# A change to a kernel

A Trainium2 kernel in raw Bass. Each change is traced through the code before it is run; then its result is given, and at the end why.

## The inputs

From the reference program:

~~~python
D_MODEL = 1024
BATCH = 1
SEQ = 512
DEPTH = 1
MEM_LEN = 256
N_HEADS_MLA = 8
QK_NOPE_DIM = 64
QK_ROPE_DIM = 32
QK_HEAD_DIM = QK_NOPE_DIM + QK_ROPE_DIM
V_HEAD_DIM = 64
Q_LORA_RANK = 3 * D_MODEL // 8
KV_LORA_RANK = D_MODEL // 4
MLA_WIDTH = N_HEADS_MLA * V_HEAD_DIM
CONV_WIDTH = D_MODEL // 2
CONV_K = 3
N_HEADS_MEM = 4
MEM_HEAD_DIM = 128
MEM_WIDTH = N_HEADS_MEM * MEM_HEAD_DIM
N_BRANCH = 3
ROPE_BASE = 10000.0
Q_BLOCK = 128
EPS = 1e-6
IN_SIZES = (Q_LORA_RANK, KV_LORA_RANK, QK_ROPE_DIM,
            CONV_WIDTH, CONV_WIDTH, CONV_WIDTH,
            MEM_WIDTH,
            MLA_WIDTH, CONV_WIDTH, MEM_WIDTH,
            N_BRANCH * D_MODEL)
IN_WIDTH = sum(IN_SIZES)
HEAD_DIM = 64
N_FOX_HEADS = 8
N_DIL_HEADS = 8
FOX_WIDTH = N_FOX_HEADS * HEAD_DIM
DIL_WIDTH = N_DIL_HEADS * HEAD_DIM
MIX_WIDTH = FOX_WIDTH + DIL_WIDTH
IN_WIDTH_2 = 3 * FOX_WIDTH + N_FOX_HEADS + 3 * DIL_WIDTH
DILATION_PATTERNS = ((128, 1), (512, 4), (2048, 16))
RMS_EPS = 1e-6
def setup_inputs(seed=0):
    out = dict(first_inputs(seed))
    for name, value in second_inputs(seed + 1).items():
        if name != "x":
            out[name + "_2"] = value
    return out
def setup_inputs(seed=0):
    import zlib
    import numpy as np
    out = dict(_drawn_inputs(seed))
    spreads = {}
    factors = {'q_norm_g': 5.464,
     'kv_norm_g': 4.503,
     'q_head_g': 5.471,
     'k_head_g': 5.435,
     'mem_norm_g': 4.305,
     'mem_q_g': 5.167,
     'mem_k_g': 5.284,
     'conv_b': 3.089,
     'norm1_g_2': 4.041,
     'b_forget_2': 50.408,
     'norm2_g_2': 2.898}
    for name, (base, spread) in spreads.items():
        noise = np.random.default_rng([zlib.crc32(name.encode()), seed]).standard_normal(out[name].shape)
        drawn = base * np.exp(spread * noise) if base else spread * noise
        out[name] = __import__('jax').numpy.asarray(drawn.astype(out[name].dtype))
    for name, factor in factors.items():
        out[name] = (out[name] * factor).astype(out[name].dtype)
    return out
~~~

## The kernel

This version passes the check below. Parts that the changes do not touch are left out, as marked.

~~~python
from contextlib import ExitStack
import numpy as np
import concourse.bass as bass
from concourse import mybir
F32 = mybir.dt.float32
F32R = mybir.dt.float32r
BF16 = mybir.dt.bfloat16
U32 = mybir.dt.uint32
I32 = mybir.dt.int32
ALU = mybir.AluOpType
ACT = mybir.ActivationFunctionType
AX = mybir.AxisListType
P = 128
D = 1024
KD = D // P
T = 512
TB = T // P
# ... lines 18 to 20 left out
QL, KVL = 3, 2
NOPE, ROPE = 64, 32
QKD = NOPE + ROPE
HALF = ROPE // 2
DH = 64
MEM_HEADS = 4
# ... lines 27 to 33 stand in the diff
BIG = 3.0e38
COLS = {}
_n = 0
for _name, _k in (("norm", 8), ("qn", 3), ("kvn", 2), ("qh", 1), ("kh", 1), ("cw", 12), ("cb", 4), ("memn", 8),
# ... lines 38 to 40 left out
NCOLS = _n
CN = {}
# ... lines 43 to 48 left out
NKEEP = CN["msf"]
LOADS = []
PROJ = []
STEPS = []
TEMPS = {}
POST_OF = []
def build_schedule():
# ... lines 56 to 60 left out
    def proj(kind, i, loads, temp=False):
# ... lines 62 to 74 left out
    def tile(kind, i, k, m, temp=False):
# ... lines 76 to 96 left out
    L = load("uv", 0, KVL * 512)
    for tb in range(TB):
# ... lines 99 to 101 left out
        for _ in range(k):
# ... lines 103 to 152 left out
    for tb in range(MB):
# ... lines 154 to 223 left out
                    qk2(j // 2 + 2, 0)
                STEPS.append(("M", a + 1))
# ... lines 226 to 233 stand in the diff
    if key == "mem":
        return KD, D, MEM
# ... lines 236 to 244 left out
def program(nc, t_in, out):
    build_schedule()
    ctx = ExitStack()
    with ctx:
        def sem(name):
            return ctx.enter_context(nc.semaphore(name))
        SB = 52480
        LOW = 2 * KD * T + NKEEP + NCOLS + NCOLS % 2 + 960 + 3 * T
        def place(name, off, shape, dt):
            with nc.sbuf_tensor(name + "_before", [P, off], F32) if off else ExitStack():
                with nc.sbuf_tensor(name, [P] + shape, dt) as buffer:
# ... lines 256 to 264 stand in the diff
        hT = region(4096, 4096, KD)
        o = 8192
# ... lines 267 to 277 left out
        lists = region(o, 3 * T, 3)
# ... lines 279 to 283 left out
        NE = 6
# ... lines 285 to 295 left out
        vA_off = o
        o += 4096
        oT = region(o, 12 * T, 12)
        oT_off = o
        o += 12 * T
        R1 = o
# ... lines 302 to 329 left out
        assert o <= SB, o
        yT = region(R1, 4096, KD)
        Q2 = region(R1 + 4096, 4 * T, 4)
# ... lines 333 to 367 stand in the diff
        ident = const[:, CN["ident"]:CN["ident"] + P]
        negid = const[:, CN["negid"]:CN["negid"] + P]
        ones = const[:, CN["ones"]:CN["ones"] + P]
        rot = const[:, CN["rot"]:CN["rot"] + P]
        iota = const[:, CN["iota"]:CN["iota"] + P]
# ... lines 373 to 375 left out
        bank = [ctx.enter_context(nc.psum_tensor(f"bank{i}", [P, T], F32)) for i in range(8)]
        pj = [bank[0], bank[1]]
# ... lines 378 to 383 stand in the diff
        s_const = sem("constants_loaded")
        s_raw = sem("masks_loaded")
# ... lines 386 to 391 left out
        s_proj = sem("projections_done")
        s_evac = sem("projections_evacuated")
# ... lines 394 to 399 left out
        s_norm = sem("norm_steps_done")
# ... lines 401 to 408 left out
        s_O = sem("head_outputs_done")
# ... lines 410 to 413 left out
        s_rc = sem("scalar_chain")
        s_sk = sem("subkeys_loaded")
# ... lines 416 to 422 stand in the diff
        s_ltc = sem("lists_copied")
        s_hx = sem("residual_transposed")
        s_hxc = sem("residual_copied")
# ... lines 426 to 433 stand in the diff
        s_gelu = sem("gelu_done")
        s_act = sem("gated_done")
        s_ahi = sem("gated_high_parts")
        s_alo = sem("gated_low_parts")
        s_uhi = sem("u_high_parts")
        s_ulo = sem("u_low_parts")
        s_vhi = sem("v_high_parts")
        s_vlo = sem("v_low_parts")
        s_hh = sem("h_high_parts")
        s_hl = sem("h_low_parts")
        s_eo = sem("expert_outputs_done")
# ... lines 445 to 449 left out
        NORMS = [s[1] for s in STEPS if s[0] == "norm"]
        norm_no = {k: i + 1 for i, k in enumerate(NORMS)}
# ... lines 452 to 455 left out
        pi = {(k, i): n for n, (k, i, _) in enumerate(PROJ)}
# ... lines 457 to 473 left out
        t_no = {s: i + 1 for i, s in enumerate(x for x in tiles if x[0] == "T")}
# ... lines 475 to 478 left out
        O_no = {s[1]: i + 1 for i, s in enumerate(x for x in STEPS if x[0] == "O")}
        post_no = {s[1:3]: s[4] for s in STEPS if s[0] == "post"}
        last_use = {}
        for n, (_, _, loads) in enumerate(PROJ):
            for L in loads:
                last_use[L] = n
        def n_keys(a):
            return MB if HEADS <= a < 12 else TB
        def q0(a, kb):
            return kb * P if a >= 12 else 0
# ... lines 489 to 494 stand in the diff
            sp.dma_start(xT, t_in["xT"]).then_inc(s_x, 16)
            sp.dma_start(cols, t_in["cols"]).then_inc(s_par, 16)
            sp.dma_start(const, t_in["const"][:, 0:NKEEP]).then_inc(s_const, 16)
            def weights(L):
                kind, i, n = LOADS[L]
                if L >= NW:
                    sp.wait_ge(s_proj, last_use[L - NW] + 1)
                sp.dma_start(ring[:, L % NW, 0:n], t_in[kind][i]).then_inc(s_w[L % NW], 16)
            for L in range(len(LOADS)):
                weights(L)
                if L == NW - 1:
                    sp.dma_start(craw, t_in["const"][:, NKEEP:NCONST]).then_inc(s_raw, 16)
                    sp.dma_start(pos_i[NOPE:QKD, :], t_in["pos"].to_broadcast([ROPE, T])).then_inc(s_pos, 16)
# ... lines 508 to 535 stand in the diff
                             .rearrange("p k n -> p (k n)")).then_inc(s_out, 16)
            sp.wait_ge(s_out, 16 * TB)
        @block.gpsimd
        def _(pool):
# ... lines 540 to 544 left out
            pool.wait_ge(s_O, 12)
# ... lines 546 to 563 left out
            def low_u(e, slot):
                pool.wait_ge(s_uhi, e + 1)
                nc.gpsimd.tensor_tensor(U2[:, slot % 2, 1].rearrange("p k e -> p (k e)"), UR[:, slot, :],
                                        U2[:, slot % 2, 0].rearrange("p k e -> p (k e)").bitcast(F32),
                                        ALU.subtract).then_inc(s_ulo, 1)
            def low_v(e, slot):
# ... lines 570 to 585 stand in the diff
            def need_aux(i):
                if i >= 2:
                    pe.wait_ge(s_auxfree[i % 2], i // 2)
            def proj(n):
                kind, i, loads = PROJ[n]
                if n >= 2:
                    pe.wait_ge(s_evac, n - 1)
                for L in loads:
                    pe.wait_ge(s_w[L % NW], 16 * (L // NW + 1))
                ps = pj[n % 2]
# ... lines 596 to 601 left out
                def tok(lhs, nk, chunk):
                    for k in range(nk):
                        L = loads[k // chunk]
# ... lines 605 to 729 left out
            def PV(a, kb):
# ... lines 731 to 755 left out
                mm(ob[:, c0:T], v, rhs, start=(kb == 0), stop=(kb == nk - 1)).then_inc(s_PV, 1)
            pe.wait_ge(s_const, 16)
            for s in STEPS:
# ... lines 759 to 768 left out
                elif s[0] == "T":
# ... lines 770 to 802 stand in the diff
                        last = nc.tensor.transpose(bank[2 * tb + dh][:, k * P:(k + 1) * P],
# ... lines 804 to 821 stand in the diff
                for k in range(KD):
                    for w, x in ((0, hh), (0, hl), (1, hh)):
                        last = mm(bank[slot % 2][:, :], U2[:, slot % 2, w, k, :], x[:, k, :],
                                  start=(k == 0 and x is hh and w == 0), stop=(k == KD - 1 and w == 1))
                last.then_inc(s_hid, 1)
            def outputs(g, half):
                pe.wait_ge(s_vlo, g * 2 + 2)
                pe.wait_ge(s_alo, g * 2 + 2)
                for u in range(8):
                    tb, dh = u // 2, u % 2
                    at_least(pe, s_ea, g * 8 + (u - 3))
                    for e in (2 * half, 2 * half + 1):
                        for wa, wv in ((0, 0), (0, 1), (1, 0)):
                            last = mm(bank[2 + u % 4][:, :], A2[:, e, wa, tb * P:(tb + 1) * P],
# ... lines 836 to 855 stand in the diff
            A = nc.scalar.activation
            chain = [0]
            def link(ins):
                chain[0] += 1
                ins.then_inc(s_rc, 1)
                act.wait_ge(s_rc, chain[0])
            def cast():
              act.wait_ge(s_raw, 16)
              act.wait_ge(s_const, 16)
              for dst, name, n in ((msf, "msf", 128), (mtf, "mtf", 128), (msd, "msd", 512), (mtd, "mtd", 512),
                                 (cnt, "cnt", 512)):
                c = CN[name] - NKEEP
                nc.scalar.copy(dst, craw[:, c:c + n]).then_inc(s_cast, 1)
              nc.scalar.copy(idb, ident).then_inc(s_cast, 1)
            def evac(n):
                kind, i, _ = PROJ[n]
                act.wait_ge(s_proj, n + 1)
                ps = pj[n % 2]
# ... lines 874 to 901 left out
                elif kind in ("uv", "v2"):
# ... lines 903 to 909 left out
                    nc.scalar.copy(V[:, i % TB, 1:HEADS:2, DH:P], src[:, 1:HEADS:2, :]).then_inc(s_evac, 1)
                elif kind == "gate":
                    A(memgate[:, i - 4, :], ps[:, :], ACT.Silu).then_inc(s_evac, 1)
                elif kind == "qm":
                    nc.scalar.copy(mq[:, i, :], ps[:, :]).then_inc(s_evac, 1)
                elif kind == "mk":
                    nc.scalar.copy(mkT[:, i, :], ps[:, 0:MEM]).then_inc(s_evac, 1)
                elif kind == "mv":
                    nc.scalar.copy(mv[:, i, :], ps[:, :]).then_inc(s_evac, 1)
                elif kind == "qk2":
# ... lines 920 to 922 left out
                    dst = (Q2, K2)[s]
                    scale = (DH ** -0.5, 1.0)[s]
                    for u in range(2):
                        ins = A(dst[0:DH, (2 * p + u) % 4, :], ps[u * DH:(u + 1) * DH, :], ACT.Copy, scale=scale)
# ... lines 927 to 933 stand in the diff
                    act.wait_ge(s_aux, auxi[("norm", key)] + 1)
                else:
                    act.wait_ge(s_squsd, j + 1 - sum(1 for k in sq0 if sq0[k] + norm_shape(k)[0] - 1 <= j))
            def norm(key):
# ... lines 938 to 999 left out
            def T_(a, kb):
# ... lines 1001 to 1005 left out
                n = tile_no[("T", a, kb)]
                A(PT[:, kb, c0:T], scb[n % 3][:, c0:T], ACT.Exp, scale=scale).then_inc(s_P, 1)
            def forget(n):
                act.wait_ge(s_fmag, 1)
                link(A(zsm[0:8, 1, :], zsm[0:8, 1, :], ACT.Exp))
                A(zsm[0:8, 1, :], zsm[0:8, 1, :], ACT.Ln, bias=1.0).then_inc(s_fch, 1)
            for s in STEPS:
# ... lines 1013 to 1022 left out
                elif s[0] == "T":
# ... lines 1024 to 1089 stand in the diff
                  scale=D ** -0.5, accum_out=fss[:, tb:tb + 1]).then_inc(s_fsq, 1)
                act.wait_ge(s_fsq, 3 * tb + 1)
                A(fss[:, 4 + tb:5 + tb], fss[:, tb:tb + 1], ACT.Ln, bias=col("eps")).then_inc(s_fsq, 1)
                act.wait_ge(s_fsq, 3 * tb + 2)
                A(fss[:, 8 + tb:9 + tb], fss[:, 4 + tb:5 + tb], ACT.Exp, scale=-0.5).then_inc(s_fsq, 1)
        @block.vector
        def _(dve):
            V = nc.vector
            chain = [0]
            def link(ins):
                chain[0] += 1
                ins.then_inc(s_d, 1)
                dve.wait_ge(s_d, chain[0])
            ended = {}
            def end(ins, s, name):
                ended[name] = (s, ended.pop(name, (s, 0))[1] + 1)
                ins.then_inc(s, 1)
# ... lines 1107 to 1191 left out
                    end(V.tensor_tensor(oT[:, a, :], ob[:, :], dtmp, ALU.mult), s_O, "s_O")
# ... lines 1193 to 1199 left out
            def post(kind, i, ns):
# ... lines 1201 to 1233 left out
                else:
# ... lines 1235 to 1238 left out
                    V.scalar_tensor_tensor(z1, z, 0.0, z0, ALU.min, ALU.subtract).then_inc(s_fmag, 1)
                    dve.wait_ge(s_fch, 1)
                    link(V.scalar_tensor_tensor(z0, z, 0.0, z1, ALU.min, ALU.subtract))
# ... lines 1242 to 1249 stand in the diff
                elif s[0] == "rope_tables":
                    rope_tables()
                elif s[0] == "rope":
                    rope(s[1], s[2])
# ... lines 1254 to 1256 left out
                    count(s[1], s[2])
                elif s[0] == "O":
# ... lines 1259 to 1282 stand in the diff
                link(V.tensor_tensor(c4, tvh[:, :, 0, :].unsqueeze(3).to_broadcast([P, 8, 16, 16]),
                                     tvh[:, :, 1, :].unsqueeze(2).to_broadcast([P, 8, 16, 16]), ALU.add))
                link(V.tensor_copy(tif, ti.rearrange("p h k -> p (h k)")))
                for h in range(8):
                    ins = V.max(cs[:, h, 0:8], ch[:, h, :])
                link(ins)
                for h in range(8):
                    ins = V.max_index(ci[:, h, 0:8], cs[:, h, 0:8], ch[:, h, :])
                link(ins)
                for h in range(8):
                    ins = V.match_replace(ch[:, h, :], cs[:, h, 0:8], ch[:, h, :], -BIG)
                link(ins)
                for h in range(8):
                    ins = V.max(cs[:, h, 8:16], ch[:, h, :])
                link(ins)
                for h in range(8):
                    ins = V.max_index(ci[:, h, 8:16], cs[:, h, 8:16], ch[:, h, :])
# ... lines 1300 to 1305 left out
                for w in range(2):
# ... lines 1307 to 1314 left out
                    link(V.tensor_tensor(q3, cbf[:, w, :].unsqueeze(2).to_broadcast([P, P, 16]),
                                         iota16.unsqueeze(1).to_broadcast([P, P, 16]), ALU.is_equal))
                    link(V.tensor_tensor(q4, q4, tf.unsqueeze(2).to_broadcast([P, 8, 16, 16]), ALU.mult))
                    link(V.tensor_reduce(sel[:, w, :], q3, AX.X, ALU.add))
                dve.wait_ge(s_ex, tb + 1)
                link(V.tensor_reduce(es[:, 0:8], e3, AX.X, ALU.add))
# ... lines 1321 to 1368 stand in the diff
                dve.wait_ge(s_fsq, 3 * (tb + 1))
                row = xT[:, 2 * tb:2 * tb + 2, :].rearrange("p k n -> p (k n)")
                V.scalar_tensor_tensor(row, row, fss[:, 8 + tb:9 + tb], gf, ALU.mult, ALU.mult).then_inc(s_fin, 1)
def _tiles(np_, w, cols_per_tile):
    K, F = w.shape
    t = w.reshape(K // 128, 128, F // cols_per_tile, cols_per_tile).transpose(2, 1, 0, 3)
    return np_.ascontiguousarray(t).reshape(F // cols_per_tile, 128, -1)
def _rows(np_, w, per):
    K, F = w.shape
# ... lines 1378 to 1393 left out
    iota = np_.broadcast_to(np_.arange(128, dtype=f), (128, 128))
# ... lines 1395 to 1412 left out
    at = _np.cumsum([0, 384, 256, 32, 512, 512, 512, 512, 512, 512, 512, 3072])
# ... lines 1414 to 1456 left out
    feed, t_in = {}, {}
# ... lines 1458 to 1460 left out
        t_in[name] = nc.dram_tensor(f"in_{name}", x.shape, _mybir.dt.from_np(x.dtype), kind="ExternalInput").ap()
# ... lines 1462 to 1465 left out
~~~

## The check

Each version is built for the chip and then run in the instruction-level simulator with its race detector on. The run must end, and the outputs must be finite and agree with the reference within bounds. A version can fail by a data race, a semaphore race, a deadlock, NaN or inf, wrong values, a read of memory that it has not written, or a refusal by the build. The simulator fills memory that was never written with NaN and refuses most reads of bytes that still belong to an earlier tile. The race detector takes semaphore waits and drains, with what follows from them, as order. Queue order serves between TensorE's matmuls and transposes, except in the row-tile case below; on another engine it does not order a compute instruction's write after an earlier compute instruction's read, whatever the distance. It also counts as data races, when nothing orders them, two engines on one PSUM bank and 32-partition quadrant, reads included; two matmuls from different row tiles of one tiling mode into one bank and quadrant; and two Pool instructions in which different Q7 cores both read or both write the same 16 partitions, the cores being counted from each operand's start partition. A wait on an engine's compute instruction covers its earlier compute instructions. Most reads of SBUF or PSUM bytes last written under another tensor's name are refused, padding included.

## Change 1, to the kernel above

~~~diff
--- before.py
+++ after.py
@@ -27,7 +27,9 @@
 EPS = 1e-6
 ATT2 = 16
 TOPK = 16
-NG = 64
+NT = 128
+NS = 64
+NG = NT - NS
 PEER_HEADS = 8
 NKEYS = 128
 NEG = -1e30
@@ -226,8 +228,12 @@
     for f in range(KD):
         post("res2", f, [tile("wo2", f, KD, P, True)])
     STEPS.append(("norm", "h2"))
+    STEPS.append(("high_h",))
     for i in range(2 * PEER_HEADS):
         tile("wq", i, KD, P)
+        if i:
+            STEPS.append(("keys", i - 1))
+    STEPS.append(("keys", 2 * PEER_HEADS - 1))
 def norm_shape(key):
     if key in ("x", "x2", "h2"):
         return KD, D, T
@@ -256,9 +262,12 @@
                     return buffer
         low = place("low", 0, [LOW], F32)
         blocks = place("blocks", LOW, [SB - LOW], F32)
-        dense = place("dense", LOW, [14352], F32)
+        TAIL = LOW + 16384 + 4096
+        staged = place("staged", LOW, [16384], F32)
+        v_raw = place("v_raw", LOW + 12288, [4, D], F32)
+        tail = place("tail", TAIL, [SB - TAIL], F32)
         def region(off, n, k=None, of=None):
-            at, base = (of, LOW) if of is not None else (low, 0) if off < LOW else (blocks, LOW)
+            at, base = of or ((low, 0) if off < LOW else (blocks, LOW))
             v = at[:, off - base:off - base + n]
             return v if k is None else v.rearrange("p (k n) -> p k n", k=k)
         xT = region(0, 4096, KD)
@@ -333,35 +342,37 @@
         K2 = region(R1 + 4096 + 4 * T, 4 * T, 4)
         VB = region(R1 + 8192, 4096).rearrange("p (t h d) -> p t h d", t=TB, h=HEADS)
         assert R1 + 12288 <= o - (T + 2) - 3 * T - 8 - T
-        pq = region(R1, 16 * T, 16)
-        sk = region(R1 + 8192, 2048, 16)
-        sc = region(vA_off, 4096, 2)
-        tk = oT_off
-        cand = region(tk, 2048)
-        eq = region(tk + 2048, 2048)
-        tv = region(tk + 4096, 256, 16)
-        ti = region(tk + 4352, 256, 16).bitcast(U32)
-        tif = region(tk + 4608, 256)
-        cs = region(tk + 4864, 128, 8)
-        ci = region(tk + 4992, 128, 8).bitcast(U32)
-        ca = region(tk + 5120, 128).bitcast(U32)
-        cbf = region(tk + 5248, 256, 2)
-        sel = region(tk + 5504, 384, 3)
-        ee = region(tk + 5888, 128)
-        es = region(tk + 6016, 16)
-        stage = region(LOW, 2 * 16384).rearrange("p (s i t) -> p s i t", s=2, i=P)
-        ohring = region(LOW + 32768, 2 * 2 * 4 * P).rearrange("p (s w u i) -> p s w u i", s=2, w=2, u=4)
-        UR = region(LOW, 4 * 1024, 4, dense)
-        VR = region(LOW + 4096, 4 * 1024, 4, dense)
-        GR = region(LOW + 8192, 4 * T, 4, dense)
-        AF = region(LOW + 10240, 4 * T, 4, dense)
-        gf = region(LOW + 12288, D, None, dense)
-        fsq = region(LOW + 13312, D, None, dense)
-        fss = region(LOW + 14336, 16, None, dense)
-        U2 = place("u_split", LOW + 14352, [2, 2, KD, P], F32R)
-        V2 = place("v_split", LOW + 14352 + 4096, [4, 2, D], F32R)
-        A2 = place("a_split", LOW + 14352 + 12288, [4, 2, T], F32R)
-        hh = place("h_high", LOW + 32768 + 2048, [KD, T], F32R)
+        def rt(off, n, k=None):
+            return region(TAIL + off, n, k, (tail, TAIL))
+        UR = rt(0, 4 * 1024, 4)
+        AF = rt(8192, 4 * T, 4)
+        pq = AF
+        GR = rt(10240, 4 * T, 4)
+        ohring = rt(10240, 2 * 2 * 4 * P).rearrange("p (s w u i) -> p s w u i", s=2, w=2, u=4)
+        sk = rt(12288, 2048, 16)
+        cand = rt(12288, 2048)
+        sc = rt(14336, 4 * T, 4)
+        eq = rt(14336, 2048)
+        gf = rt(12288, D)
+        fsq = rt(13312, D)
+        fss = rt(14336, 16)
+        tva = rt(16384, 1024, 4).rearrange("p t (h k) -> p t h k", h=16)
+        tia = rt(17408, 1024, 4).rearrange("p t (h k) -> p t h k", h=16).bitcast(U32)
+        tif = rt(18432, 256)
+        cs = rt(18688, 128, 8)
+        ci = rt(18816, 128, 8).bitcast(U32)
+        ca = rt(18944, 128).bitcast(U32)
+        cbf = rt(19072, 256, 2)
+        sel = rt(19328, 384, 3)
+        ee = rt(19712, 128)
+        es = rt(19840, 16)
+        assert TAIL + 19856 <= SB
+        stage = staged[:, :].rearrange("p (i t) -> p i t", i=P)
+        VR = v_raw
+        U2 = place("u_split", TAIL + 4096, [2, 2, KD, P], F32R)
+        V2 = place("v_split", LOW, [4, 2, D], F32R)
+        A2 = place("a_split", LOW + 8192, [4, 2, T], F32R)
+        hh = place("h_high", LOW + 16384, [KD, T], F32R)
         hl = place("h_low", 4096, [KD, T], F32R)
         craw = region(oT_off, NCONST - NKEEP)
         pos_i = ebuf[:, 0, :].bitcast(I32)
@@ -378,6 +389,7 @@
         ax = [bank[2], bank[7]]
         scb = [bank[3], bank[4], bank[5]]
         ob = bank[6]
+        kept = nc.dram_tensor("kept_hidden", (NS, P, T), F32, kind="Internal").ap()
         gates = nc.dram_tensor("gates", (NKEYS, P, T), F32, kind="Internal").ap()
         s_x = sem("x_loaded")
         s_par = sem("params_loaded")
@@ -416,7 +428,10 @@
         s_cos = sem("angles_ready")
         s_qs = sem("key_scores_done")
         s_qe = sem("key_scores_copied")
+        s_half = sem("halves_sorted")
         s_tk = sem("topk_blocks_done")
+        s_kept = [sem(f"hidden_kept_slot{i}") for i in range(4)]
+        s_h = [sem(f"hidden_back_{i}") for i in range(2)]
         s_sm = sem("rank_differences_ready")
         s_ex = sem("rank_exponentials_done")
         s_lt = sem("lists_transposed")
@@ -426,8 +441,8 @@
         s_oh = sem("onehots_ready")
         s_gm = [sem(f"gate_groups_done_bank{i}") for i in range(2)]
         s_ge = [sem(f"gate_groups_copied_bank{i}") for i in range(2)]
-        s_gst = [sem(f"gates_stored_stage{i}") for i in range(2)]
-        s_u = [sem(f"u_tiles_{i}") for i in range(2)]
+        s_gst = sem("gates_stored")
+        s_u = [sem(f"u_tile_in_slot{i}") for i in range(4)]
         s_v = [sem(f"v_tiles_{i}") for i in range(2)]
         s_g = [sem(f"g_tiles_{i}") for i in range(2)]
         s_hid = sem("hidden_done")
@@ -489,6 +504,15 @@
         def at_least(eng, sem, value):
             if not isinstance(value, int) or value > 0:
                 eng.wait_ge(sem, value)
+        def rounds(eng, n, body, first=False, last=False):
+            a, b = int(first), n - int(last)
+            if first:
+                body(0, False)
+            if b > a:
+                with eng.Fori(a, b) as it:
+                    body(it, False)
+            if last:
+                body(n - 1, True)
         block = ctx.enter_context(nc.Block())
         @block.sync
         def _(sp):
@@ -508,28 +532,55 @@
                     sp.dma_start(memT, t_in["memT"]).then_inc(s_mem, 16)
             sp.wait_ge(s_O, len(O_no))
             sp.dma_start(sk, t_in["sk"]).then_inc(s_sk, 16)
+            def load_u(e, slot):
+                at_least(sp, s_ulo, e - 3)
+                sp.dma_start(UR[:, slot, :], t_in["uT"][bass.ds(e, 1)].rearrange("s p n -> p (s n)"))\
+                    .then_inc(s_u[slot], 16)
+            def keep(e, slot):
+                sp.wait_ge(s_gelu, e + 1)
+                sp.dma_start(kept[bass.ds(e, 1)].rearrange("s p n -> p (s n)"), AF[:, slot, :])\
+                    .then_inc(s_kept[slot], 16)
+            sp.wait_ge(s_proj, pi[("wo2", KD - 1)] + 1)
+            for e in range(4):
+                load_u(e, e)
             for tb in range(TB):
-                sp.wait_ge(s_ge[0], 16 * (tb + 1))
-                sp.wait_ge(s_ge[1], 16 * (tb + 1))
+                def tiles_of_block(it, _):
+                    for u in range(4):
+                        keep(it * 4 + (16 * tb + u), u)
+                        load_u(it * 4 + (16 * tb + u + 4), u)
+                rounds(sp, 4, tiles_of_block)
+                for u in range(2):
+                    sp.wait_ge(s_ge[u], 16 * (tb + 1))
                 for c in range(4):
                     sp.dma_start(gates[32 * c:32 * c + 32, :, tb * P:(tb + 1) * P].rearrange("i j t -> j i t"),
-                                 stage[:, tb % 2, 32 * c:32 * c + 32, :]).then_inc(s_gst[tb % 2], 16)
-            for i in range(2):
-                sp.wait_ge(s_gst[i], 16 * 4 * TB // 2)
-            def expert_loads(g, half):
-                sl = slice(2 * half, 2 * half + 2)
-                at_least(sp, s_ulo, g * 2 - 2)
-                sp.dma_start(UR[:, sl], t_in["uT"][bass.ts(g, 2)].rearrange("s p n -> p s n")).then_inc(s_u[half], 16)
+                                 stage[:, 32 * c:32 * c + 32, :]).then_inc(s_gst, 16)
+                sp.wait_ge(s_gst, 64 * (tb + 1))
+            for u in range(4):
+                sp.wait_ge(s_kept[u], 16 * NS // 4)
+            v2w = t_in["v"].rearrange("(w g) p n -> g p w n", w=2)
+            g2w = gates.rearrange("(w g) p n -> g p w n", w=2)
+            def load_group(g, half):
                 at_least(sp, s_vlo, g * 2 - 2)
-                sp.dma_start(VR[:, sl], t_in["v"][bass.ts(g, 2)].rearrange("s p n -> p s n")).then_inc(s_v[half], 16)
+                sp.dma_start(VR[:, 2 * half:2 * half + 2, :], v2w[bass.ds(g, 1)].rearrange("s p w n -> p (s w) n"))\
+                    .then_inc(s_v[half], 16)
                 at_least(sp, s_act, g * 2 - 2)
-                sp.dma_start(GR[:, sl], gates[bass.ts(g, 2)].rearrange("s p n -> p s n")).then_inc(s_g[half], 16)
-            expert_loads(0, 0)
-            expert_loads(1, 1)
+                sp.dma_start(GR[:, 2 * half:2 * half + 2, :], g2w[bass.ds(g, 1)].rearrange("s p w n -> p (s w) n"))\
+                    .then_inc(s_g[half], 16)
+                at_least(sp, s_alo, g * 2 - 2)
+                sp.dma_start(AF[:, 2 * half, :], kept[bass.ds(g, 1)].rearrange("s p n -> p (s n)"))\
+                    .then_inc(s_h[half], 16)
+            for u in range(2):
+                sp.wait_ge(s_ge[u], T // 8)
+            load_group(0, 0)
+            load_group(1, 1)
             sp.dma_start(gf, t_in["gf"].to_broadcast([P, D])).then_inc(s_gf, 16)
-            with sp.Fori(1, NG // 2) as it:
-                for half in range(2):
-                    expert_loads(it * 2 + half, half)
+            def group_loads(it, last):
+                for q in range(4):
+                    if not last:
+                        load_u(it * 4 + (NS + q + 4), q)
+                    if not last or q < 2:
+                        load_group(it * 4 + (q + 2), q % 2)
+            rounds(sp, NG // 4, group_loads, last=True)
             for tb in range(TB):
                 sp.wait_ge(s_fin, tb + 1)
                 sp.dma_start(out[tb * P:(tb + 1) * P, :], xT[:, 2 * tb:2 * tb + 2, :]
@@ -570,16 +621,16 @@
                 pool.wait_ge(s_vhi, e + 1)
                 nc.gpsimd.tensor_tensor(V2[:, slot, 1], VR[:, slot, :], V2[:, slot, 0].bitcast(F32),
                                         ALU.subtract).then_inc(s_vlo, 1)
-            def low_parts(e, last):
-                for u in range(4):
-                    if not last or u < 2:
-                        low_u(e + (u + 2), (u + 2) % 4)
-                    low_v(e + u, u)
             low_u(0, 0)
             low_u(1, 1)
-            with pool.Fori(0, NG // 2 - 1) as it:
-                low_parts(it * 4, False)
-            low_parts(2 * NG - 4, True)
+            rounds(pool, NS // 4, lambda it, _: [low_u(it * 4 + (u + 2), (u + 2) % 4) for u in range(4)])
+            def low_parts(it, last):
+                for q in range(4):
+                    if not last or q < 2:
+                        low_u(it * 4 + (NS + q + 2), (q + 2) % 4)
+                    for w in range(2):
+                        low_v(it * 8 + (2 * q + w), 2 * (q % 2) + w)
+            rounds(pool, NG // 4, low_parts, last=True)
         @block.tensor
         def _(pe):
             mm = nc.tensor.matmul
@@ -770,33 +821,19 @@
                     T_(s[1], s[2])
                 elif s[0] == "PV":
                     PV(s[1], s[2])
-            pe.wait_ge(s_sk, 16)
+                elif s[0] == "keys":
+                    i = s[1]
+                    if i == 0:
+                        pe.wait_ge(s_sk, 16)
+                    pe.wait_ge(s_evac, pi[("wq", i)] + 1)
+                    if i >= 4:
+                        pe.wait_ge(s_qe, i - 3)
+                    for tb in range(TB):
+                        last = mm(bank[3 + i % 4][:, tb * P:(tb + 1) * P], pq[:, i % 4, tb * P:(tb + 1) * P],
+                                  sk[:, i, :], start=True, stop=True)
+                    last.then_inc(s_qs, 1)
+            pe.wait_ge(s_qe, 2 * PEER_HEADS)
             pe.wait_ge(s_evac, len(PROJ))
-            def key_scores(tb):
-                for c in range(4):
-                    n = 4 * tb + c
-                    if n >= 4:
-                        pe.wait_ge(s_qe, n - 3)
-                    for u in range(4):
-                        hp = 4 * c + u
-                        last = mm(bank[2 + n % 4][:, u * P:(u + 1) * P], pq[:, hp, tb * P:(tb + 1) * P], sk[:, hp, :],
-                                  start=True, stop=True)
-                    last.then_inc(s_qs, 1)
-            def lists_out(tb):
-                pe.wait_ge(s_tk, tb + 1)
-                if tb >= 2:
-                    pe.wait_ge(s_ltc, tb - 1)
-                for w in range(3):
-                    last = nc.tensor.transpose(bank[tb % 2][:, w * P:(w + 1) * P], sel[:, w, :], ident)
-                last.then_inc(s_lt, 1)
-            key_scores(0)
-            key_scores(1)
-            for tb in range(TB):
-                lists_out(tb)
-                if tb + 2 < TB:
-                    key_scores(tb + 2)
-            pe.wait_ge(s_ltc, TB)
-            pe.wait_ge(s_qe, 4 * TB)
             for tb in range(TB):
                 for dh in range(2):
                     for k in range(4):
@@ -804,18 +841,20 @@
                                                    xT[:, 4 * dh + k, tb * P:(tb + 1) * P], ident)
             last.then_inc(s_hx, 1)
             pe.wait_ge(s_hxc, 8)
-            def gate_groups(it, first):
-                for u in range(2):
-                    pe.wait_ge(s_oh, it * 2 + (u + 1))
-                    if not first:
-                        pe.wait_ge(s_ge[u], it)
-                    for k in range(4):
-                        last = mm(bank[u][:, k * P:(k + 1) * P], ohring[:, u, 1, k, :], ohring[:, u, 0, k, :],
-                                  start=True, stop=True)
-                    last.then_inc(s_gm[u], 1)
-            gate_groups(0, True)
-            with pe.Fori(1, T // 8) as it:
-                gate_groups(it, False)
+            def lists_out(tb):
+                pe.wait_ge(s_tk, tb + 1)
+                if tb >= 1:
+                    pe.wait_ge(s_ltc, tb)
+                for w in range(3):
+                    last = nc.tensor.transpose(bank[4][:, w * P:(w + 1) * P], sel[:, w, :], ident)
+                last.then_inc(s_lt, 1)
+            def gate_group(n, u):
+                pe.wait_ge(s_oh, n * 2 + (u + 1))
+                at_least(pe, s_ge[u], n)
+                for k in range(4):
+                    last = mm(bank[2 + u][:, k * P:(k + 1) * P], ohring[:, u, 1, k, :], ohring[:, u, 0, k, :],
+                              start=True, stop=True)
+                last.then_inc(s_gm[u], 1)
             def hidden(e, slot):
                 pe.wait_ge(s_ulo, e + 1)
                 at_least(pe, s_gelu, e - 1)
@@ -836,20 +875,26 @@
                                       V2[:, e, wv, dh * T:(dh + 1) * T],
                                       start=(e == 2 * half and wa == wv), stop=(e > 2 * half and wa == 1))
                     last.then_inc(s_eo, 1)
+            pe.wait_ge(s_hl, KD)
+            for tb in range(TB):
+                rounds(pe, 2, lambda it, _: [hidden(it * 4 + (16 * tb + u), u) for u in range(4)], first=tb == 0)
+                lists_out(tb)
+                def with_gates(it, _):
+                    for u in range(4):
+                        hidden(it * 4 + (16 * tb + 8 + u), u)
+                        for k in range(4):
+                            gate_group(it * 8 + (16 * tb + 2 * u + k // 2), k % 2)
+                rounds(pe, 2, with_gates, first=tb == 0)
             for u in range(2):
                 pe.wait_ge(s_ge[u], T // 8)
-            pe.wait_ge(s_hl, KD)
-            for slot in range(4):
-                hidden(slot, slot)
-                if slot % 2 == 1 and slot > 1:
-                    outputs(0, 0)
-            with pe.Fori(1, NG // 2) as it:
-                hidden(it * 4, 0)
-                hidden(it * 4 + 1, 1)
-                outputs(it * 2 - 1, 1)
-                hidden(it * 4 + 2, 2)
-                hidden(it * 4 + 3, 3)
-                outputs(it * 2, 0)
+            def group_products(it, first):
+                for q in range(4):
+                    hidden(it * 4 + (NS + q), q)
+                    if not first or q:
+                        outputs(it * 4 + (q - 1), (q - 1) % 2)
+            group_products(0, True)
+            with pe.Fori(1, NG // 4) as it:
+                group_products(it, False)
             outputs(NG - 1, 1)
         @block.scalar
         def _(act):
@@ -927,7 +972,9 @@
                     ins.then_inc(s_evac, 1)
                 else:
                     assert kind == "wq"
-                    nc.scalar.copy(pq[:, i, :], ps[:, :]).then_inc(s_evac, 1)
+                    if i >= 4:
+                        act.wait_ge(s_qs, i - 3)
+                    nc.scalar.copy(pq[:, i % 4, :], ps[:, :]).then_inc(s_evac, 1)
             def square_summed(j):
                 key = max((k for k in sq0 if sq0[k] <= j), key=lambda k: sq0[k])
                 if j == sq0[key] + norm_shape(key)[0] - 1:
@@ -1024,66 +1071,72 @@
                     T_(s[1], s[2])
                 elif s[0] == "post" and s[1] == "forget":
                     forget(s[3][0])
-            def rank_exp(tb):
-                act.wait_ge(s_sm, tb + 1)
-                A(ee, ee, ACT.Exp).then_inc(s_ex, 1)
-            def lists_out(tb):
-                act.wait_ge(s_lt, tb + 1)
-                nc.scalar.copy(lists[:, :, tb * P:(tb + 1) * P],
-                               bank[tb % 2][:, 0:3 * P].rearrange("p (w t) -> p w t", w=3)).then_inc(s_ltc, 1)
-            def scores_out(tb):
-                if tb >= 2:
-                    act.wait_ge(s_tk, tb - 1)
-                for c in range(4):
-                    n = 4 * tb + c
-                    act.wait_ge(s_qs, n + 1)
-                    nc.scalar.copy(sc[:, tb % 2, c * T:(c + 1) * T], bank[2 + n % 4][:, :]).then_inc(s_qe, 1)
-            scores_out(0)
-            scores_out(1)
-            for tb in range(TB):
-                rank_exp(tb)
-                lists_out(tb)
-                if tb + 2 < TB:
-                    scores_out(tb + 2)
+                elif s[0] == "high_h":
+                    act.wait_ge(s_norm, norm_no["h2"])
+                    for k in range(KD):
+                        nc.scalar.copy(hh[:, k, :], hT[:, k, :]).then_inc(s_hh, 1)
+                elif s[0] == "keys":
+                    i = s[1]
+                    act.wait_ge(s_qs, i + 1)
+                    if i >= 4:
+                        act.wait_ge(s_half, i - 3)
+                    nc.scalar.copy(sc[:, i % 4, :], bank[3 + i % 4][:, :]).then_inc(s_qe, 1)
             act.wait_ge(s_hx, 1)
             for b in range(8):
                 nc.scalar.copy(xT[:, b, :], bank[b][:, :]).then_inc(s_hxc, 1)
-            for k in range(KD):
-                nc.scalar.copy(hh[:, k, :], hT[:, k, :]).then_inc(s_hh, 1)
-            act.wait_ge(s_tk, TB)
-            for tb in range(TB):
-                if tb >= 2:
-                    act.wait_ge(s_gst[tb % 2], 16 * 4 * (tb // 2))
-                with act.Fori(0, 16) as it:
-                    for u in range(2):
-                        act.wait_ge(s_gm[u], it + (16 * tb + 1))
-                        dst = stage[:, tb % 2, :, bass.ds(it * 8 + 4 * u, 4)].rearrange("p i t -> p t i")
-                        nc.scalar.copy(dst, bank[u][:, :].rearrange("p (t i) -> p t i", t=4)).then_inc(s_ge[u], 1)
-            def high_u(e, slot, turn):
-                if slot % 2 == 0:
-                    act.wait_ge(s_u[slot // 2], turn * 16 + 16)
+            def high_u(e, slot):
+                act.wait_ge(s_u[slot], (e - slot) * 4 + 16)
                 at_least(act, s_hid, e - 1)
                 nc.scalar.copy(U2[:, slot % 2, 0].rearrange("p k e -> p (k e)"), UR[:, slot, :]).then_inc(s_uhi, 1)
-            def expert_tiles(turn, last):
+            def kept_tile(e, slot):
+                act.wait_ge(s_hid, e + 1)
+                at_least(act, s_kept[slot], (e - slot) * 4)
+                A(AF[:, slot, :], bank[slot % 2][:, :], ACT.Gelu).then_inc(s_gelu, 1)
+                high_u(e + 2, (slot + 2) % 4)
+            def copy_group(tb, n, u, t):
+                act.wait_ge(s_gm[u], n + 1)
+                nc.scalar.copy(stage[:, :, bass.ds(t, 4)].rearrange("p i t -> p t i"),
+                               bank[2 + u][:, :].rearrange("p (t i) -> p t i", t=4)).then_inc(s_ge[u], 1)
+            high_u(0, 0)
+            high_u(1, 1)
+            for tb in range(TB):
                 for u in range(4):
-                    e = turn * 4 + u
-                    act.wait_ge(s_hid, e + 1)
-                    at_least(act, s_alo, e - 3)
-                    A(AF[:, u, :], bank[u % 2][:, :], ACT.Gelu).then_inc(s_gelu, 1)
-                    if not last or u < 2:
-                        high_u(e + 2, (u + 2) % 4, turn + (u + 2) // 4)
-                    if u % 2 == 0:
-                        act.wait_ge(s_v[u // 2], turn * 16 + 16)
-                    at_least(act, s_eo, turn * 16 + (8 * (u // 2) - 8))
-                    nc.scalar.copy(V2[:, u, 0], VR[:, u, :]).then_inc(s_vhi, 1)
-                    act.wait_ge(s_act, e + 1)
-                    nc.scalar.copy(A2[:, u, 0], AF[:, u, :]).then_inc(s_ahi, 1)
-            high_u(0, 0, 0)
-            high_u(1, 1, 0)
-            expert_tiles(0, False)
-            with act.Fori(1, NG // 2 - 1) as it:
-                expert_tiles(it, False)
-            expert_tiles(NG // 2 - 1, True)
+                    kept_tile(16 * tb + u, u)
+                act.wait_ge(s_sm, tb + 1)
+                A(ee, ee, ACT.Exp).then_inc(s_ex, 1)
+                for u in range(4):
+                    kept_tile(16 * tb + 4 + u, u)
+                act.wait_ge(s_lt, tb + 1)
+                nc.scalar.copy(lists[:, :, tb * P:(tb + 1) * P],
+                               bank[4][:, 0:3 * P].rearrange("p (w t) -> p w t", w=3)).then_inc(s_ltc, 1)
+                if tb:
+                    act.wait_ge(s_gst, 64 * tb)
+                def with_gates(it, _):
+                    for u in range(4):
+                        kept_tile(it * 4 + (16 * tb + 8 + u), u)
+                        for k in range(4):
+                            copy_group(tb, it * 8 + (16 * tb + 2 * u + k // 2), k % 2, it * 64 + (16 * u + 4 * k))
+                rounds(act, 2, with_gates, first=tb == 0)
+            for u in range(4):
+                act.wait_ge(s_kept[u], 16 * NS // 4)
+            act.wait_ge(s_gst, 64 * TB)
+            def expert_groups(it, last):
+                for q in range(4):
+                    g, half = it * 4 + q, q % 2
+                    act.wait_ge(s_v[half], it * 32 + (16 * (q // 2) + 16))
+                    at_least(act, s_eo, g * 8 - 8)
+                    for w in range(2):
+                        nc.scalar.copy(V2[:, 2 * half + w, 0], VR[:, 2 * half + w, :]).then_inc(s_vhi, 1)
+                    act.wait_ge(s_act, g * 2 + 1)
+                    nc.scalar.copy(A2[:, 2 * half, 0], AF[:, 2 * half, :]).then_inc(s_ahi, 1)
+                    act.wait_ge(s_hid, g + (NS + 1))
+                    at_least(act, s_alo, g * 2 - 2)
+                    A(AF[:, 2 * half + 1, :], bank[q % 2][:, :], ACT.Gelu).then_inc(s_gelu, 1)
+                    if not last or q < 2:
+                        high_u(g + (NS + 2), (q + 2) % 4)
+                    act.wait_ge(s_act, g * 2 + 2)
+                    nc.scalar.copy(A2[:, 2 * half + 1, 0], AF[:, 2 * half + 1, :]).then_inc(s_ahi, 1)
+            rounds(act, NG // 4, expert_groups, first=True, last=True)
             for tb in range(TB):
                 act.wait_ge(s_ea, NG * 8)
                 A(fsq, xT[:, 2 * tb:2 * tb + 2, :].rearrange("p k n -> p (k n)"), ACT.Square,
@@ -1242,8 +1295,26 @@
                     link(V.tensor_scalar(z0, z0, -1.0, None, ALU.mult))
                     link(V.memset(z1, 1.0))
                     end(V.tensor_tensor_scan(z2, z1, z0, 0.0, ALU.mult, ALU.add), s_post, "s_post")
+            def sorted_half(i):
+                dve.wait_ge(s_qe, i + 1)
+                b = sc[:, i % 4, :].rearrange("p (t k) -> p t k", t=TB)
+                for tb in range(TB):
+                    ins = V.max(tva[:, tb, i, 0:8], b[:, tb, :])
+                link(ins)
+                for tb in range(TB):
+                    ins = V.max_index(tia[:, tb, i, 0:8], tva[:, tb, i, 0:8], b[:, tb, :])
+                link(ins)
+                for tb in range(TB):
+                    ins = V.match_replace(b[:, tb, :], tva[:, tb, i, 0:8], b[:, tb, :], -BIG)
+                link(ins)
+                for tb in range(TB):
+                    ins = V.max(tva[:, tb, i, 8:16], b[:, tb, :])
+                link(ins)
+                for tb in range(TB):
+                    ins = V.max_index(tia[:, tb, i, 8:16], tva[:, tb, i, 8:16], b[:, tb, :])
+                end(ins, s_half, "s_half")
             for s in STEPS:
-                if s[0] in ("norm", "rope", "O", "post"):
+                if s[0] in ("norm", "rope", "O", "post", "keys"):
                     settle()
                 if s[0] == "norm":
                     norm(s[1])
@@ -1259,24 +1330,14 @@
                     O(s[1])
                 elif s[0] == "post":
                     post(s[1], s[2], s[3])
-            for tb in range(TB):
-                dve.wait_ge(s_qe, 4 * (tb + 1))
-                b = sc[:, tb % 2, :].rearrange("p (h k) -> p h k", h=16)
-                for hp in range(16):
-                    ins = V.max(tv[:, hp, 0:8], b[:, hp, :])
-                link(ins)
-                for hp in range(16):
-                    ins = V.max_index(ti[:, hp, 0:8], tv[:, hp, 0:8], b[:, hp, :])
-                link(ins)
-                for hp in range(16):
-                    ins = V.match_replace(b[:, hp, :], tv[:, hp, 0:8], b[:, hp, :], -BIG)
-                link(ins)
-                for hp in range(16):
-                    ins = V.max(tv[:, hp, 8:16], b[:, hp, :])
-                link(ins)
-                for hp in range(16):
-                    ins = V.max_index(ti[:, hp, 8:16], tv[:, hp, 8:16], b[:, hp, :])
-                link(ins)
+                elif s[0] == "keys":
+                    sorted_half(s[1])
+            for k in range(KD):
+                dve.wait_ge(s_hh, k + 1)
+                dve.wait_ge(s_proj, len(PROJ))
+                V.tensor_tensor(hl[:, k, :], hT[:, k, :], hh[:, k, :].bitcast(F32), ALU.subtract).then_inc(s_hl, 1)
+            def retrieve(tb):
+                tv, ti = tva[:, tb], tia[:, tb]
                 tvh = tv.rearrange("p (h w) k -> p h w k", w=2)
                 c4 = cand.rearrange("p (h a b) -> p h a b", h=8, a=16)
                 ch = cand.rearrange("p (h n) -> p h n", h=8)
@@ -1321,48 +1382,44 @@
                 link(V.reciprocal(es[:, 8:16], es[:, 0:8]))
                 V.tensor_tensor(sel[:, 2, :].rearrange("p (h k) -> p h k", h=8), e3,
                                 es[:, 8:16].unsqueeze(2).to_broadcast([P, 8, 16]), ALU.mult).then_inc(s_tk, 1)
-            for k in range(KD):
-                dve.wait_ge(s_hh, k + 1)
-                V.tensor_tensor(hl[:, k, :], hT[:, k, :], hh[:, k, :].bitcast(F32), ALU.subtract).then_inc(s_hl, 1)
-            dve.wait_ge(s_ltc, TB)
-            dve.wait_ge(s_tk, TB)
-            def onehots(it, first):
-                for u in range(2):
-                    if not first:
-                        dve.wait_ge(s_gm[u], it)
-                    for k in range(4):
-                        t = it * 8 + (4 * u + k)
-                        V.tensor_scalar(ohring[:, u, 0, k, :], iota, lists[:, 0, bass.ds(t, 1)],
-                                        lists[:, 2, bass.ds(t, 1)], ALU.is_equal, ALU.mult)
-                        ins = V.tensor_scalar(ohring[:, u, 1, k, :], iota, lists[:, 1, bass.ds(t, 1)], None,
-                                              ALU.is_equal)
-                    ins.then_inc(s_oh, 1)
-            onehots(0, True)
-            with dve.Fori(1, T // 8) as it:
-                onehots(it, False)
-            def gated(turn, half):
-                for u in (2 * half, 2 * half + 1):
-                    e = turn * 4 + u
-                    if u % 2 == 0:
-                        dve.wait_ge(s_g[half], turn * 16 + 16)
-                    dve.wait_ge(s_gelu, e + 1)
-                    V.tensor_tensor(AF[:, u, :], AF[:, u, :], GR[:, u, :], ALU.mult).then_inc(s_act, 1)
-                    dve.wait_ge(s_ahi, e + 1)
-                    V.tensor_tensor(A2[:, u, 1], AF[:, u, :], A2[:, u, 0].bitcast(F32), ALU.subtract)\
+            def onehots(n, u, t):
+                at_least(dve, s_gm[u], n)
+                for k in range(4):
+                    V.tensor_scalar(ohring[:, u, 0, k, :], iota, lists[:, 0, bass.ds(t + k, 1)],
+                                    lists[:, 2, bass.ds(t + k, 1)], ALU.is_equal, ALU.mult)
+                    ins = V.tensor_scalar(ohring[:, u, 1, k, :], iota, lists[:, 1, bass.ds(t + k, 1)], None,
+                                          ALU.is_equal)
+                ins.then_inc(s_oh, 1)
+            for tb in range(TB):
+                retrieve(tb)
+                dve.wait_ge(s_ltc, tb + 1)
+                rounds(dve, P // 8, lambda it, _: [
+                    onehots(it + 16 * tb, u, it * 8 + (P * tb + 4 * u)) for u in range(2)], first=tb == 0)
+            def gated(g, half, it, q):
+                for w in range(2):
+                    slot = 2 * half + w
+                    if w == 0:
+                        dve.wait_ge(s_g[half], it * 32 + (16 * (q // 2) + 16))
+                        dve.wait_ge(s_h[half], it * 32 + (16 * (q // 2) + 16))
+                    else:
+                        dve.wait_ge(s_gelu, g + (NS + 1))
+                    V.tensor_tensor(AF[:, slot, :], AF[:, slot, :], GR[:, slot, :], ALU.mult).then_inc(s_act, 1)
+                    dve.wait_ge(s_ahi, g * 2 + (w + 1))
+                    V.tensor_tensor(A2[:, slot, 1], AF[:, slot, :], A2[:, slot, 0].bitcast(F32), ALU.subtract)\
                         .then_inc(s_alo, 1)
             def add_outputs(g):
                 for u in range(8):
                     dve.wait_ge(s_eo, g * 8 + (u + 1))
                     V.tensor_tensor(xT[:, u, :], xT[:, u, :], bank[2 + u % 4][:, :], ALU.add).then_inc(s_ea, 1)
             dve.wait_ge(s_hxc, 8)
-            gated(0, 0)
-            gated(0, 1)
-            add_outputs(0)
-            with dve.Fori(1, NG // 2) as it:
-                gated(it, 0)
-                add_outputs(it * 2 - 1)
-                gated(it, 1)
-                add_outputs(it * 2)
+            def expert_groups(it, first):
+                for q in range(4):
+                    gated(it * 4 + q, q % 2, it, q)
+                    if not first or q:
+                        add_outputs(it * 4 + (q - 1))
+            expert_groups(0, True)
+            with dve.Fori(1, NG // 4) as it:
+                expert_groups(it, False)
             add_outputs(NG - 1)
             dve.wait_ge(s_gf, 16)
             for tb in range(TB):
~~~

### Trace

1. Inventory, in diff order.
- Constants: `NT = 128`, `NS = 64`, `NG = 64` keep `NG` but change its meaning.
- Schedule: `high_h` follows norm h2, and `keys` i-1 follows wq tile i.
- Placement: `staged`, `v_raw`, `tail`, moved `U2`, `V2`, `A2`, `hh`; `pq` and `sc` shrink to four slots; `tva`/`tia` hold all blocks.
- DRAM and semaphores: `kept`; `s_half`, `s_kept[4]`, `s_h[2]`, one `s_gst`, `s_u[4]`.
- `rounds` wraps loops on all engines.
- SP: `load_u`, `keep`, `load_group`. Pool: 16 rounds of four low_u, then pairs.
- PE: keys in banks 3..6, lists in bank 4, gates in banks 2/3, hidden in 0/1, outputs in 2..5.
- ACT: `kept_tile`, `copy_group`, `expert_groups`. DVE: `sorted_half`, `retrieve`, `onehots`, `gated`.

2. Placement in words relative to LOW. V2 is 4*2*1024 = 8192 at 0; A2 is 4096 at 8192; `v_raw` is 4096 at 12288, ending at 16384; hh is 4096 at 16384, ending at 20480 = TAIL. `staged` covers 0..16384. From TAIL: UR 0..4096, U2 4096..8192, AF/pq 8192..10240, GR/ohring 10240..12288, sk/cand 12288..14336, sc/eq 14336..16384, tva 16384..17408, tia to 18432, small ones to 19856. The phases share staged with V2/A2/VR, and the named aliases. The assert needs NKEEP + NCOLS (padded) at most 1456. The definitions are left out, so that total cannot be formed.

3. Does early hh hit the weight ring while wq projections run? The old assert gives R1 <= 52480 - 12288 - 2570 = 37622, so vA_off = R1 - 10240 <= 27382. LOW is at least 10688 + 640, so hh begins at 27712 or later, past vA_off. The ring's line is left out; buffers ahead of vA_off are clear. The oT and vA bytes are dead: ACT waits `s_norm` for h2, which follows the res2 posts and so the wo2 matmuls.

4. Early loads. sk goes out after `s_O` reaches its total, so scores and PVs are finished. UR goes out after `s_proj` for the last wo2 tile, the last reader of oT. Temporaries that norm h2 might hold there are on left-out lines.

5. Keys pipeline. For i=0 PE waits `s_sk` and `s_evac`, and writes bank 3. For i=4 it waits `s_qe` 1 before reusing bank 3. ACT's wq evacuation for i=4 waits `s_qs` 1 before overwriting pq slot 0; PE issued keys(0) before proj(4), so there is no cycle. ACT copy 4 waits `s_half` 1. For i=15: `s_qs` 12, `s_half` 12. Each score block is tokens by keys, which matches `b[:, tb, :]`.

6. Is the final `max_index` ordered before `retrieve(0)`? It ends with `s_half` and no settle follows. The first instruction of retrieve reads only tva, last written by a linked `V.max`. That instruction is itself linked, and its wait covers the earlier max_index, so `tif` from `ti` is safe and eq may later overwrite sc. cand over sk: DVE has waited `s_qe` 16, which implies `s_qs` 16.

7. hl over hT at 4096. DVE waits `s_hh` k+1 and `s_proj` at len(PROJ), so ACT and PE have finished with slice k. Each instruction reads hT[k] under `low` and writes the same bytes under `h_low`; later slices keep their old name. PE waits `s_hl` 8.

8. Block tb=0. ACT does tiles 0..3, waits `s_sm` 1, does 4..7, waits `s_lt` 1. PE does hidden 0..7, then lists_out after `s_tk` 1. DVE gets `s_ex` after tile 3, hence no cycle. SP: keep(0) at `s_gelu` 1, load_u(4) at `s_ulo` 1. ACT high_u(10) waits `s_u[2]` 48, the third load in slot 2 (2, 6, 10). Tile 8 waits `s_kept[0]` 32, the keeps of tiles 0 and 4. Correct.

9. Gates. Group n = 8it + 2u + k//2, bank k%2; ACT's token is 64it + 16u + 4k = 8n + 4(k%2), equal to the one-hot's t within its block. For the third group PE waits `s_ge[0]` 1, which ACT gives after tile 8. DVE reuses a slot after `s_gm[u]` n. Middle, tb=2: n starts at 32, counts wait 32. Last, tb=3: n=63. The `s_oh` threshold is 2n+u+1, up to 128.

10. Stage reuse: ACT waits `s_gst` 64*tb before block tb's copies. Is SP stuck then? SP needs `s_ge` 16*tb, already given at the previous block's end, and loads up to e=16tb+3 were made before. After `s_gst` it serves the next keeps. sel is reused by DVE after `s_ltc` tb+1. Clear.

11. Second phase, g=0. SP has waited all keeps (256 each), `s_gst` 256 and both `s_ge` 64 before VR, GR and AF loads; so staged, ohring and kept tiles are settled. V2's writer ACT waits the same stores. `(w g)` with w=2 gives v and gate blocks g and g+64; kept[g] is the first and hidden(64+g) the second, so slots agree.

12. Cycle test for group g. ACT vhi needs `s_eo` 8g-8, outputs(g-2), earlier on PE. gelu needs hidden(64+g), issued before outputs(g-1). outputs(g-1) at u=4 waits `s_ea` 8(g-1)+1, from DVE after gated(g), which needs that gelu and A2 copies, all available. Pool takes low_u(66+g) before low_v(g); high_u(66+g) comes from ACT group g after its vhi. SP's load_u(66+g) waits `s_ulo` 63+g and sits behind load_group(g-1), whose counts 2g-4 are done. Closed.

13. Slot reuse and shared counts. AF[2half] is reloaded at `s_alo` 2g-2; AF[2half+1] is rewritten at the same count; A2 and V2 at `s_eo` 8g-8. `s_v`, `s_g`, `s_h` each have one load in flight: the next is issued only after a consumer past the earlier wait. Threshold 32it + 16(q//2) + 16: g=0 gives 16, g=2 gives 32, g=63 gives 512. Last round: load_u reaches 127 at it=14, load_group reaches 63, low_u and high_u reach 127.

14. Final overlays: gf over cand is loaded after every `s_ge`, past all retrieves. fsq and fss are written after `s_ea` 512. Banks: hidden 0/1 are read by ACT at `s_gelu` e-1; bank 4 by ACT before the `s_ge` PE waits on; outputs 2..5 under `s_ea`.

15. Build legality: the merges `p (s n)` and `p (s w) n` have s of size 1, so no real stride is joined. The Trainium skill does not say how the builder treats this; it remains a small risk. Operands stay on permitted memories: Pool touches no PSUM, DMAs only SBUF and DRAM.

16. Weighing. No unordered pair, miscount or cycle appears on printed lines. The riskiest new access is ACT and DMA writing V2, A2 and VR over the staged gates, closed by `act.wait_ge(s_gst, 64 * TB)` and SP's `sp.wait_ge(s_gst, 64 * (tb + 1))`. Residual doubt lies in left-out placements and size-one merges. The forecast is a pass.

Verdict before the run: it passes the check (chance of passing: 77 in 100).

### Result

The version deadlocked.

~~~text
DeadlockException: Deadlock detected!
simulate(): machine quiescent with 24 timeline(s) still parked — deadlock:
  core 0 I-10125: parked on SemWait { wait: SyncWait { sync_type: semaphore, id: 144, ant_name: Some("key_scores_copied"), wait_mode: sem_ge_imm, wait_value: Some(1), wait_reg: None }, receive_overhead_ns: 7 }
  core 0 I-316: parked on SemWait { wait: SyncWait { sync_type: semaphore, id: 114, ant_name: Some("projections_done"), wait_mode: sem_ge_imm, wait_value: Some(152), wait_reg: None }, receive_overhead_ns: 0 }
  core 0 I-3744: parked on SemWait { wait: SyncWait { sync_type: semaphore, id: 141, ant_name: Some("subkeys_loaded"), wait_mode: sem_ge_imm, wait_value: Some(16), wait_reg: None }, receive_overhead_ns: 12 }
[cut]
~~~

## Trying a fix

Two of these three waits form a ring. I-10125 is DVE's `sorted_half(0)`, wanting key_scores_copied 1. I-3744 is PE's `keys` 0, wanting subkeys_loaded 16. I-316, wanting projections_done 152, is likely SP inside `weights`, before a ring slot is reused. SP issues `sk` only after the whole loop over `LOADS`. The change puts `("keys", 0)` right after wq tile 1, so PE stops there with `pi[("wq", 1)] + 1` projections done, while `last_use[L - NW] + 1` asks for a later one. In the old order every projection came before the key scores. One repair is to issue `sk` before SP can wait for wq tile 2. Just before the first load whose reuse wait names wq tile 0 or later, its weights are already out, and its completion also puts `sk` behind norm h2.

~~~diff
--- before.py
+++ after.py
@@ -525,5 +525,10 @@
                     sp.wait_ge(s_proj, last_use[L - NW] + 1)
                 sp.dma_start(ring[:, L % NW, 0:n], t_in[kind][i]).then_inc(s_w[L % NW], 16)
+            sk_at = next(L for L in range(NW, len(LOADS)) if last_use[L - NW] >= pi[("wq", 0)])
             for L in range(len(LOADS)):
+                if L == sk_at:
+                    sp.wait_ge(s_proj, pi[("wq", 0)] + 1)
+                    sp.wait_ge(s_O, len(O_no))
+                    sp.dma_start(sk, t_in["sk"]).then_inc(s_sk, 16)
                 weights(L)
                 if L == NW - 1:
@@ -531,6 +536,4 @@
                     sp.dma_start(pos_i[NOPE:QKD, :], t_in["pos"].to_broadcast([ROPE, T])).then_inc(s_pos, 16)
                     sp.dma_start(memT, t_in["memT"]).then_inc(s_mem, 16)
-            sp.wait_ge(s_O, len(O_no))
-            sp.dma_start(sk, t_in["sk"]).then_inc(s_sk, 16)
             def load_u(e, slot):
                 at_least(sp, s_ulo, e - 3)
~~~

PE can finish wq tile 0 without `sk`, so SP passes its new wait, issues `sk` and then waits for later projections, which PE can now reach. The count of `s_sk` stays 16. The load comes earlier than before, but after the projection that reads norm h2's result, so norm temporaries should be dead. The main risk is a fault in the later phases, or in the left-out placements, that the early stop hid. Chance of passing: 72 in 100.

The patched version passed the check.

The run confirms that `sk` issued at `sk_at` removes the ring, and that no later fault was hidden; the patched version was not run on a chip. It does not show that the bytes of `sk` would be free any earlier. The patch cures the fault and keeps the interleaved key steps. Its added waits cost little order: the load at `sk_at` waits for wq tile 0 or a later projection anyway. Running all `keys` after the wq tiles instead would need more than the four slots of `pq`.

## Why change 1 failed

A queue issues in program order, so a load inherits every wait in front of it. None of those waits may need work that the load's consumer does only after waiting for the load. Both halves stand in the printed SP and PE blocks. Before the change, `pe.wait_ge(s_sk, 16)` came after every projection, so the late place of the load was harmless.

A chip would hang too: the waits are unsatisfiable by the code alone, and the Trainium skill's page "Debugging Trainium Hangs" lists such waits as a cause of hangs.

The trace in hindsight. Step 5 went wrong. It said "For i=0 PE waits `s_sk` and `s_evac`" and tested only the pq, bank and sc rings, without asking when SP raises `s_sk`. Step 4 looked at the sk load only for what it overwrites, though the printed SP block places it after the whole weights loop. The exact `NW` is not printed, but `if L >= NW:` and the 16 wq tiles made the waits of the remaining weight loads the question to ask.

Step 16's "No unordered pair, miscount or cycle appears on printed lines" was false as to the cycle. Step 12 sought cycles in the expert phase, which the failing run did not reach. Step 15's doubt about size-one merges was settled by the runs: the build produced a program, and the patched version passed with those merges in place.

To carry over. When a wait for a load moves earlier on the consuming engine, find the load in its issuing queue and check every wait ahead of it: none may need work that the consumer does only after the moved wait.
